# A change to a kernel

A Trainium2 kernel in Tile. Each change is traced through the code before it is run; then its result is given, and at the end why.

## The inputs

From the reference program:

~~~python
D_MODEL = 2048
BATCH = 1
SEQ = 256
DEPTH = 1
N_MEM = 256
HG_HEADS = 16
HG_KDIM = 128
HG_VDIM = 128
D_HG = HG_HEADS * HG_KDIM
D_HG_V = HG_HEADS * HG_VDIM
M2_HEADS = 32
M2_HEADDIM = 64
D_M2 = M2_HEADS * M2_HEADDIM
M2_GROUPS = 8
M2_DSTATE = 128
M2_CONV = 4
D_XBC = D_M2 + 2 * M2_GROUPS * M2_DSTATE
CHUNK = 64
XA_HEADS = 4
XA_HEADDIM = D_MODEL // XA_HEADS
D_FF = 5632
FFN_CONV = 3
NORM_EPS = 1e-6
M2_NORM_EPS = 1e-5
LB_FLOOR = 1e-30
IN_SPLITS = (D_HG, D_HG, D_HG_V, D_HG_V, D_M2, D_XBC, M2_HEADS, D_MODEL, D_MODEL)
N_IN = D_HG + D_HG + D_HG_V + D_HG_V + D_M2 + D_XBC + M2_HEADS + D_MODEL + D_MODEL
kernel_name = "hybrid_hgrn2_mamba2_gated_xattn_convglu"
_drawn_inputs = setup_inputs
def setup_inputs(seed: int = 0) -> dict:
    key = jax.random.key(seed)
    ks = jax.random.split(key, 32)
    L = DEPTH
    f32 = jnp.float32
    def nrm(k, shape, scale):
        return jax.random.normal(k, shape, f32) * scale
    dt0 = jnp.exp(jax.random.uniform(ks[8], (L, M2_HEADS), f32) * (math.log(0.1) - math.log(0.001))
                  + math.log(0.001))
    return {
        "x": nrm(ks[0], (BATCH, SEQ, D_MODEL), 1.0),
        "mem": nrm(ks[1], (BATCH, N_MEM, D_MODEL), 1.0),
        "mix_norm_g": 1.0 + nrm(ks[2], (L, D_MODEL), 0.02),
        "w_in": nrm(ks[3], (L, D_MODEL, N_IN), D_MODEL ** -0.5),
        "hg_lb_logits": 1.0 + nrm(ks[4], (L, D_HG), 0.3),
        "hg_norm_g": 1.0 + nrm(ks[5], (L, D_HG_V), 0.02),
        "m2_conv_w": nrm(ks[6], (L, M2_CONV, D_XBC), M2_CONV ** -0.5),
        "m2_conv_b": nrm(ks[7], (L, D_XBC), 0.02),
        "m2_dt_bias": dt0 + jnp.log(-jnp.expm1(-dt0)),
        "m2_A_log": jnp.log(jax.random.uniform(ks[9], (L, M2_HEADS), f32, 1.0, 16.0)),
        "m2_D": 1.0 + nrm(ks[10], (L, M2_HEADS), 0.1),
        "m2_norm_g": 1.0 + nrm(ks[11], (L, D_M2), 0.02),
        "w_branch_hg": nrm(ks[12], (L, D_HG_V, D_MODEL), D_HG_V ** -0.5),
        "w_branch_m2": nrm(ks[13], (L, D_M2, D_MODEL), D_M2 ** -0.5),
        "w_out": nrm(ks[14], (L, D_MODEL, D_MODEL), D_MODEL ** -0.5),
        "mem_norm_g": 1.0 + nrm(ks[15], (D_MODEL,), 0.02),
        "xa_norm_g": 1.0 + nrm(ks[16], (L, D_MODEL), 0.02),
        "xa_wq": nrm(ks[17], (L, D_MODEL, D_MODEL), D_MODEL ** -0.5),
        "xa_wkv": nrm(ks[18], (L, D_MODEL, 2 * D_MODEL), D_MODEL ** -0.5),
        "xa_wo": nrm(ks[19], (L, D_MODEL, D_MODEL), D_MODEL ** -0.5),
        "ffn_norm_g": 1.0 + nrm(ks[20], (L, D_MODEL), 0.02),
        "ffn_w_up": nrm(ks[21], (L, D_MODEL, 2 * D_FF), D_MODEL ** -0.5),
        "ffn_conv_w": nrm(ks[22], (L, FFN_CONV, D_FF), FFN_CONV ** -0.5),
        "ffn_conv_b": nrm(ks[23], (L, D_FF), 0.02),
        "ffn_w_down": nrm(ks[24], (L, D_FF, D_MODEL), D_FF ** -0.5),
        "final_norm_g": 1.0 + nrm(ks[25], (D_MODEL,), 0.02),
    }
def setup_inputs(seed=0):
    import zlib
    import numpy as np
    out = dict(_drawn_inputs(seed))
    spreads = {}
    factors = {'hg_norm_g': 5.746,
     'm2_conv_b': 4.096,
     'm2_norm_g': 6.069,
     'mem_norm_g': 8.0,
     'xa_norm_g': 8.0,
     'ffn_norm_g': 4.325,
     'ffn_conv_b': 6.233,
     'final_norm_g': 2.725}
    for name, (base, spread) in spreads.items():
        noise = np.random.default_rng([zlib.crc32(name.encode()), seed]).standard_normal(out[name].shape)
        drawn = base * np.exp(spread * noise) if base else spread * noise
        out[name] = __import__('jax').numpy.asarray(drawn.astype(out[name].dtype))
    for name, factor in factors.items():
        out[name] = (out[name] * factor).astype(out[name].dtype)
    return out
~~~

## The kernel

This version passes the check below.

~~~python
from contextlib import ExitStack
import numpy as np
import concourse.bass as bass
import concourse.tile as tile
from concourse import mybir
from concourse._compat import with_exitstack
F32 = mybir.dt.float32
F32R = mybir.dt.float32r
I32 = mybir.dt.int32
U8 = mybir.dt.uint8
AF = mybir.ActivationFunctionType
ALU = mybir.AluOpType
AX = mybir.AxisListType
PSUM = bass.MemoryType.PSUM
DRAM = bass.MemoryType.DRAM
P = 128
T = 256
D = 2048
KD = D // P
FF = 5632
KF = FF // P
FP = 4
FPK = KF // FP
HEADS = 16
GROUPS = 8
EPS = 1e-6
M2_EPS = 1e-5
LN2 = 0.6931471805599453
LEVELS = (1, 2, 4, 8, 16, 32, 64)
PCOLS = {}
_off = 0
for _n, _w in (("mem_g", KD), ("mix_g", KD), ("xa_g", KD), ("ffn_g", KD), ("fin_g", KD),
               ("hg_g", KD), ("m2_g", KD), ("lb", KD), ("m2_cw", 128), ("m2_cb", 32),
               ("m2_d", KD), ("f_cw", KF * 3), ("f_cb", KF), ("dtb", 1), ("alog", 1)):
    PCOLS[_n] = (_off, _w)
    _off += _w
NPAR = _off
SMALL = 5
B = 32
MASKW = SMALL * B
CONSTW = P + T + P + B
@with_exitstack
def hybrid_trunk(ctx, tc, xT, memT, par, cst, msk, w_ka, w_va, w_hg, w_hv, w_ghg, w_bhg, w_dt,
                 w_m2, w_gm2, w_bm2, w_out, w_q, w_o, w_up, w_dn, outT):
    nc = tc.nc
    V, S, G, PE = nc.vector, nc.scalar, nc.gpsimd, nc.tensor
    cp = ctx.enter_context(tc.tile_pool(name="cp", bufs=1))
    dp = ctx.enter_context(tc.tile_pool(name="dp", bufs=1, space=DRAM))
    big = ctx.enter_context(tc.tile_pool(name="big", bufs=1))
    wp = ctx.enter_context(tc.tile_pool(name="wp", bufs=3))
    pj = ctx.enter_context(tc.tile_pool(name="pj", bufs=4, space=PSUM))
    pl = ctx.enter_context(tc.tile_pool(name="pl", bufs=2, space=PSUM))
    pm_ = ctx.enter_context(tc.tile_pool(name="pmisc", bufs=2, space=PSUM))
    nc.scalar.preload_act_table_set("natural_log_exp_and_others")
    order = [w_ka[n] for n in range(KD)]
    for h in range(HEADS):
        if h % 4 == 0:
            order += [w_hv[h // 4, i] for i in range(4)]
        order += [w_hg[h, i] for i in range(3)]
    order += [w_dt[0]] + [w_m2[0, i] for i in range(6)]
    for n in range(KD):
        order += [w_ghg[n], w_bhg[n]]
    for g in range(1, GROUPS):
        order += [w_m2[g, i] for i in range(6)]
    NF = 3
    order += [w_gm2[n] for n in range(NF)]
    for n in range(KD):
        if n + NF < KD:
            order.append(w_gm2[n + NF])
        order.append(w_bm2[n])
    order += [w_out[n] for n in range(KD)]
    order += [w_q[n] for n in range(KD)]
    order += [w_va[g, i] for g in range(4) for i in range(4)]
    order += [w_o[n] for n in range(KD)]
    order += [w_up[c, i] for c in range(KF) for i in range(2)]
    order += [w_dn[n, i] for n in range(KD) for i in range(FP)]
    AHEAD = 2
    WB = 5
    ready = []
    state = {"issued": 0, "used": 0}
    def halves(w, c, d):
        raw, cols, parts = w
        half = (cols // 256) * 128
        a, b = (0, half) if c < half else (half, cols)
        if c == a:
            hi = wp.tile([P, 1024], F32R, name="hi", bufs=WB)
            lo = wp.tile([P, 1024], F32R, name="lo", bufs=WB)
            parts.append((a, b, hi, lo))
        _, _, hi, lo = parts[-1]
        S.copy(out=hi[:, c - a:d - a], in_=raw[:, c:d])
        V.tensor_tensor(out=lo[:, c - a:d - a], in0=raw[:, c:d],
                        in1=hi[:, c - a:d - a].bitcast(F32), op=ALU.subtract)
    def fetch(pool=wp, name="raw", bufs=3):
        src = order[state["issued"]]
        state["issued"] += 1
        w = (pool.tile([P, 2048], F32, name=name, bufs=bufs), src.shape[1], [])
        return src, w
    def issue():
        src, w = fetch()
        cols = w[1]
        nc.sync.dma_start(out=w[0][:, 0:cols], in_=src)
        half = (cols // 256) * 128
        halves(w, 0, half)
        halves(w, half, cols)
        ready.append(w[2])
    background = []
    def step():
        for gen in list(background):
            if next(gen, False) is False:
                background.remove(gen)
    def drain():
        while background:
            step()
    def prefetch(ahead):
        while state["issued"] < min(state["used"] + ahead, len(order)):
            issue()
    def weights():
        step()
        prefetch(1 + AHEAD)
        state["used"] += 1
        return viewer(ready.pop(0))
    def viewer(parts):
        def view(j, width):
            for a, b, hi, lo in parts:
                if a <= j * width < b:
                    o = j * width - a
                    return hi[:, o:o + width], lo[:, o:o + width]
        return view
    def mm_pair(ps, w, j, hl, first, last):
        wh, wl = w(j, P)
        if last:
            PE.matmul(ps[:, 0:T], lhsT=wl, rhs=hl[:, 0:T], start=False, stop=False)
            PE.matmul(ps, lhsT=wh, rhs=hl, start=first, stop=True)
        else:
            PE.matmul(ps, lhsT=wh, rhs=hl, start=first, stop=False)
            PE.matmul(ps[:, 0:T], lhsT=wl, rhs=hl[:, 0:T], start=False, stop=False)
    def mm_three(ps, w, j, hl, first, last):
        wh, wl = w(j, P)
        PE.matmul(ps[:, 0:T], lhsT=wh, rhs=hl[:, 0:T], start=first, stop=False)
        PE.matmul(ps[:, 0:T], lhsT=wh, rhs=hl[:, T:2 * T], start=False, stop=False)
        PE.matmul(ps[:, 0:T], lhsT=wl, rhs=hl[:, 0:T], start=False, stop=last)
    def project(hl):
        w = weights()
        ps = pj.tile([P, 512], F32, name="proj")
        for k in range(KD):
            mm_pair(ps, w, k, hl[:, k, :], k == 0, k == KD - 1)
        return ps
    def project_tok(hl):
        ps = [pj.tile([P, 512], F32, name="proj") for _ in range(2)]
        for i in range(4):
            w = weights()
            for j in range(4):
                k = 4 * i + j
                wh, wl = w(j, 512)
                for g in range(2):
                    x1 = hl[:, k, g * P:(g + 1) * P]
                    x2 = hl[:, k, T + g * P:T + (g + 1) * P]
                    PE.matmul(ps[g], lhsT=x1, rhs=wh, start=(k == 0), stop=False)
                    PE.matmul(ps[g], lhsT=x1, rhs=wl, start=False, stop=False)
                    PE.matmul(ps[g], lhsT=x2, rhs=wh, start=False, stop=(k == KD - 1))
        return ps
    def join(pool, ps, out):
        tmp = pool.tile([P, T], F32, name="jt", bufs=2)
        S.copy(out=tmp, in_=ps[:, T:2 * T])
        V.tensor_tensor(out=out, in0=ps[:, 0:T], in1=tmp, op=ALU.add)
    def join_add(pool, ps, res, out):
        tmp = pool.tile([P, T], F32, name="jt", bufs=2)
        V.tensor_tensor(out=out, in0=ps[:, 0:T], in1=res, op=ALU.add)
        S.copy(out=tmp, in_=ps[:, T:2 * T])
        V.tensor_tensor(out=out, in0=out, in1=tmp, op=ALU.add)
    def split_scaled(dst, src, g):
        S.activation(out=dst[:, 0:T], in_=src, func=AF.Copy, scale=g)
        V.scalar_tensor_tensor(out=dst[:, T:2 * T], in0=src, scalar=g, in1=dst[:, 0:T].bitcast(F32),
                               op0=ALU.mult, op1=ALU.subtract)
    def split(dst, src):
        S.copy(out=dst[:, 0:T], in_=src)
        V.tensor_tensor(out=dst[:, T:2 * T], in0=src, in1=dst[:, 0:T].bitcast(F32), op=ALU.subtract)
    def rsqrt(out, ps, scale, eps_t):
        S.activation(out=out, in_=ps, func=AF.Ln, bias=eps_t, scale=scale)
        S.activation(out=out, in_=out, func=AF.Exp, scale=-0.5)
    def sumsq(pool, acc, src, first):
        if first:
            S.activation(out=acc, in_=src, func=AF.Square)
        else:
            sq = pool.tile([P, T], F32, name="sq", bufs=2)
            S.activation(out=sq, in_=src, func=AF.Square)
            V.tensor_tensor(out=acc, in0=acc, in1=sq, op=ALU.add)
    def row_rsqrt(pool, out, acc):
        ps = pm_.tile([P, 512], F32, name="misc")
        PE.matmul(ps[:, 0:T], lhsT=ones, rhs=acc, start=True, stop=True)
        rsqrt(out, ps[:, 0:T], 1.0 / D, eps_t)
    def col_rsqrt(out, acc):
        ps = pm_.tile([P, 512], F32, name="misc")
        for g in range(2):
            PE.matmul(ps[:, g:g + 1], lhsT=acc[:, g * P:(g + 1) * P], rhs=ones[:, 0:1],
                      start=True, stop=True)
        rsqrt(out, ps[:, 0:2], 1.0 / D, eps_t)
    s1 = big.tile([P, KD, 512], F32R, name="s1")
    s2 = big.tile([P, KD, 512], F32R, name="s2")
    par_t = cp.tile([P, NPAR], F32, name="par_t")
    cst_t = cp.tile([P, CONSTW], F32, name="cst_t")
    msk_t = cp.tile([P, MASKW], U8, name="msk_t")
    ones = cp.tile([P, P], F32, name="ones")
    eps_t = cp.tile([P, 1], F32, name="eps_t")
    eps2_t = cp.tile([P, 1], F32, name="eps2_t")
    G.memset(ones, 1.0)
    G.memset(eps_t, EPS)
    G.memset(eps2_t, M2_EPS)
    def pc(name, i=0, n=1):
        o, _ = PCOLS[name]
        return par_t[:, o + i:o + i + n]
    eye = cst_t[:, 0:P]
    smask = cst_t[:, P:P + T]
    tri = cst_t[:, P + T:P + T + P]
    eyeb = cst_t[:, P + T + P:CONSTW]
    kT_d = dp.tile([P, KD, T], F32, name="kT_d")
    h2_d = dp.tile([P, KD, T], F32, name="h2_d")
    cum_d = dp.tile([32, T], F32, name="cum_d")
    r_mc = cp.tile([P, 2], F32, name="r_mc")
    with tc.tile_pool(name="st", bufs=1) as st:
        mraw = st.tile([P, KD, T], F32, name="mraw")
        xraw = big.tile([P, KD, T], F32, name="h")
        mski = st.tile([P, MASKW], I32, name="mski")
        macc = st.tile([P, T], F32, name="macc")
        xacc = st.tile([P, T], F32, name="xacc")
        r_mb = st.tile([P, T], F32, name="r_mb")
        r_xb = st.tile([P, T], F32, name="r_xb")
        nc.sync.dma_start(out=par_t[:, 0:8 * KD], in_=par[:, 0:8 * KD])
        first = [fetch(st, "raw0", 3) for _ in range(3)]
        pss = [pj.tile([P, 512], F32, name="proj") for _ in first]
        for k0, k1 in ((0, 2), (2, 4), (4, 8), (8, 12), (12, 16)):
            nc.sync.dma_start(out=mraw[:, k0:k1, :], in_=memT[:, k0:k1, :])
            for src, w in first:
                nc.sync.dma_start(out=w[0][:, P * k0:P * k1], in_=src[:, P * k0:P * k1])
            for k in range(k0, k1):
                split_scaled(s1[:, k, :], mraw[:, k, :], pc("mem_g", k))
            for (_, w), ps in zip(first, pss):
                halves(w, P * k0, P * k1)
                for k in range(k0, k1):
                    mm_pair(ps, viewer(w[2]), k, s1[:, k, :], k == 0, k == KD - 1)
            for k in range(k0, k1):
                sumsq(st, macc, mraw[:, k, :], k == 0)
        state["used"] = len(first)
        prefetch(AHEAD)
        for n in range(KD):
            ps = pss[n] if n < len(pss) else project(s1)
            if n == 0:
                row_rsqrt(st, r_mb, macc)
                col_rsqrt(r_mc, macc)
            if 3 <= n < 7:
                k = 4 * n - 12
                nc.sync.dma_start(out=xraw[:, k:k + 4, :], in_=xT[:, k:k + 4, :])
            if n == 7:
                nc.sync.dma_start(out=par_t[:, 8 * KD:NPAR], in_=par[:, 8 * KD:NPAR])
                nc.sync.dma_start(out=cst_t, in_=cst)
                nc.sync.dma_start(out=mski, in_=msk)
            if 4 <= n < 8:
                for k in range(4 * n - 16, 4 * n - 12):
                    sumsq(st, xacc, xraw[:, k, :], k == 0)
            if n == 7:
                row_rsqrt(st, r_xb, xacc)
            if 7 <= n < 15:
                for k in (2 * n - 14, 2 * n - 13):
                    u = st.tile([P, T], F32, name="u", bufs=2)
                    V.scalar_tensor_tensor(out=u, in0=xraw[:, k, :], scalar=pc("mix_g", k),
                                           in1=r_xb, op0=ALU.mult, op1=ALU.mult)
                    split(s2[:, k, :], u)
            kt = st.tile([P, T], F32, name="kt", bufs=2)
            join(st, ps, kt)
            V.tensor_tensor(out=kt, in0=kt, in1=r_mb, op=ALU.mult)
            nc.sync.dma_start(out=kT_d[:, n, :], in_=kt)
        V.tensor_copy(out=msk_t, in_=mski)
        lb = st.tile([P, 4, KD], F32, name="lb")
        V.tensor_tensor(out=lb[:, 0], in0=pc("lb", 0, KD), in1=pc("lb", 0, KD), op=ALU.subtract)
        S.activation(out=lb[:, 0], in_=lb[:, 0], func=AF.Exp)
        V.reciprocal(out=lb[:, 1], in_=lb[:, 0])
        V.tensor_tensor(out=lb[:, 0], in0=lb[:, 0], in1=lb[:, 1], op=ALU.mult)
        V.tensor_tensor(out=lb[:, 1], in0=lb[:, 0], in1=lb[:, 0], op=ALU.subtract)
        qsc = cp.tile([P, KD], F32, name="qsc")
        V.tensor_scalar(out=qsc, in0=lb[:, 1], scalar1=-(P ** -0.5), scalar2=P ** -0.5,
                        op0=ALU.mult, op1=ALU.add)
        V.tensor_scalar(out=lb[:, 2], in0=lb[:, 1], scalar1=1e-30, scalar2=2.0 ** 60,
                        op0=ALU.max, op1=ALU.mult)
        S.activation(out=lb[:, 3], in_=lb[:, 2], func=AF.Ln)
        lnl = cp.tile([P, KD], F32, name="lnl")
        nlnl = cp.tile([P, KD], F32, name="nlnl")
        V.tensor_scalar(out=lnl, in0=lb[:, 3], scalar1=-60.0 * LN2, scalar2=None, op0=ALU.add)
        V.tensor_scalar(out=nlnl, in0=lnl, scalar1=-1.0, scalar2=None, op0=ALU.mult)
    pm = big.tile([P, KD, T], F32, name="h")
    mx = ctx.enter_context(ExitStack())
    mp = mx.enter_context(tc.tile_pool(name="mp", bufs=1))
    ab = [mp.tile([P, 3 * P], F32, name=f"a{i}") for i in range(2)]
    for a in ab:
        G.memset(a, 0.0)
    def softplus_neg_abs(x, w, absolute=False):
        if not absolute:
            S.activation(out=w, in_=x, func=AF.Abs)
            x = w
        S.activation(out=w, in_=x, func=AF.Exp, scale=-1.0)
        S.activation(out=w, in_=w, func=AF.Ln, bias=1.0)
    def free(t, off, dims):
        return bass.AP(t.tensor, t.offset + off, [list(t.ap[0])] + [list(d) for d in dims])
    vtok = {}
    def hg_project(h):
        if h % 4 == 0:
            ps = project_tok(s2)
            v = mp.tile([P, 2, 512], F32, name="vc", bufs=2)
            for g in range(2):
                S.copy(out=v[:, g, :], in_=ps[g])
            vtok["v"] = v
        v = vtok["v"]
        kq = mp.tile([P, 2, T], F32, name="kq", bufs=2)
        zz = mp.tile([P, 2, T], F32, name="sz", bufs=2)
        ps = project(s2)
        tmp = mp.tile([P, T], F32, name="jt", bufs=2)
        S.activation(out=tmp, in_=ps[:, T:2 * T], func=AF.Copy, scale=qsc[:, h:h + 1])
        V.scalar_tensor_tensor(out=kq[:, 1, :], in0=ps[:, 0:T], scalar=qsc[:, h:h + 1], in1=tmp,
                               op0=ALU.mult, op1=ALU.add)
        ps = project(s2)
        join(mp, ps, zz[:, 0, :])
        ps = project(s2)
        join(mp, ps, zz[:, 1, :])
        return kq, zz, v
    def hg_scan(h, kq, zz, v):
        hv = (h % 4) * P
        w = mp.tile([P, 3, T], F32, name="w", bufs=1)
        S.activation(out=w[:, 0:2, :], in_=zz, func=AF.Abs)
        S.activation(out=w[:, 2, :], in_=zz[:, 0, :], func=AF.Abs, bias=nlnl[:, h:h + 1])
        softplus_neg_abs(w, w, absolute=True)
        lf = mp.tile([P, T], F32, name="lf", bufs=1)
        V.tensor_scalar(out=lf, in0=zz[:, 0, :], scalar1=lnl[:, h:h + 1], scalar2=0.0,
                        op0=ALU.max, op1=ALU.min)
        V.tensor_tensor(out=lf, in0=lf, in1=w[:, 0, :], op=ALU.subtract)
        V.tensor_tensor(out=lf, in0=lf, in1=w[:, 2, :], op=ALU.add)
        bb = mp.tile([P, 2, T], F32, name="bb", bufs=1)
        V.tensor_tensor_scan(out=bb[:, 1, :], data0=smask, data1=lf, initial=0.0,
                             op0=ALU.mult, op1=ALU.add)
        S.mul(out=bb[:, 0, :], in_=bb[:, 1, :], mul=-1.0)
        t = mp.tile([P, T], F32, name="t", bufs=1)
        V.scalar_tensor_tensor(out=t, in0=zz[:, 0, :], scalar=0.0, in1=w[:, 0, :],
                               op0=ALU.max, op1=ALU.add)
        S.activation(out=kq[:, 0, :], in_=t, func=AF.Exp, scale=-1.0)
        so = mp.tile([P, T], F32, name="so", bufs=2)
        V.scalar_tensor_tensor(out=so, in0=zz[:, 1, :], scalar=0.0, in1=w[:, 1, :],
                               op0=ALU.min, op1=ALU.subtract)
        S.activation(out=so, in_=so, func=AF.Exp)
        l1 = mp.tile([P, P], F32, name="l1", bufs=1)
        S.activation(out=l1, in_=lf[:, 1:T:2], func=AF.Exp)
        e = [mp.tile([P, 3, T], F32, name=f"e{j}", bufs=1) for j in range(2)]
        lev = {hw: e[i // 3][:, i % 3, :] for i, hw in enumerate(LEVELS[1:])}
        for j in range(2):
            for hw in LEVELS[1 + 3 * j:4 + 3 * j]:
                nb = T // (2 * hw)
                V.tensor_tensor(out=lev[hw].rearrange("p (n c i) -> p n c i", c=2, i=hw),
                                in0=free(bb, 0, [(2 * hw, nb), (T + hw, 2), (1, hw)]),
                                in1=free(bb, hw - 1, [(2 * hw, nb), (T, 2), (0, hw)]),
                                op=ALU.subtract)
            S.activation(out=e[j], in_=e[j], func=AF.Exp)
        ec = mp.tile([P, T], F32, name="ec", bufs=1)
        S.activation(out=ec[:, 0:P], in_=bb[:, 0, 0:P], func=AF.Exp, bias=bb[:, 1, P - 1:P])
        S.activation(out=ec[:, P:T], in_=bb[:, 1, P:T], func=AF.Exp)
        yield True
        V.tensor_tensor(out=l1, in0=l1, in1=kq[:, 1, 1:T:2], op=ALU.mult)
        for hw in LEVELS[1:]:
            nb = T // (2 * hw)
            ev = lev[hw].rearrange("p (n c i) -> p n c i", c=2, i=hw)
            V.tensor_tensor(out=ev, in0=ev, in1=free(kq, 0, [(2 * hw, nb), (T + hw, 2), (1, hw)]),
                            op=ALU.mult)
        ecv = ec.rearrange("p (c i) -> p c i", c=2)
        V.tensor_tensor(out=ecv, in0=ecv, in1=free(kq, 0, [(T + P, 2), (1, P)]), op=ALU.mult)
        yield True
        a = ab[h % 2]
        lp = pl.tile([P, 512], F32, name="lev")
        for blk in range(P // B):
            rows = slice(blk * B, (blk + 1) * B)
            for g in range(2):
                t0 = g * P + blk * B
                k_ = kq[:, 0, t0:t0 + B]
                PE.matmul(lp[rows, g * B:(g + 1) * B], lhsT=k_, rhs=kq[:, 1, t0:t0 + B],
                          start=True, stop=True)
                PE.matmul(lp[rows, 2 * B + g * B // 2:2 * B + (g + 1) * B // 2], lhsT=k_,
                          rhs=l1[:, t0 // 2:(t0 + B) // 2], start=True, stop=True)
                for i, hw in enumerate(LEVELS[1:SMALL]):
                    o = 3 * B + (2 * i + g) * B
                    PE.matmul(lp[rows, o:o + B], lhsT=lev[hw][:, t0:t0 + B],
                              rhs=lev[hw][:, t0:t0 + B], start=True, stop=True)
        sm = mp.tile([P, 2, B], F32, name="sm", bufs=1)
        V.tensor_tensor(out=sm, in0=lp[:, 0:2 * B].rearrange("p (g t) -> p g t", g=2),
                        in1=free(eyeb, 0, [(0, 2), (1, B)]), op=ALU.mult)
        V.copy_predicated(out=sm[:, :, 1:B:2], mask=free(msk_t, 1, [(0, 2), (2, B // 2)]),
                          data=lp[:, 2 * B:3 * B].rearrange("p (g t) -> p g t", g=2))
        for i in range(1, SMALL):
            o = B + 2 * i * B
            V.copy_predicated(out=sm, mask=free(msk_t, i * B, [(0, 2), (1, B)]),
                              data=lp[:, o:o + 2 * B].rearrange("p (g t) -> p g t", g=2))
        yield True
        ps = pm_.tile([P, 512], F32, name="misc")
        for g in range(2):
            for s0 in (0, 2 * B):
                t0 = g * P + s0
                PE.matmul(ps[s0:s0 + B, g * B:(g + 1) * B], lhsT=lev[32][:, t0:t0 + B],
                          rhs=lev[32][:, t0 + B:t0 + 2 * B], start=True, stop=True)
            t0 = g * P
            PE.matmul(ps[0:2 * B, P + 2 * g * B:P + 2 * (g + 1) * B],
                      lhsT=lev[64][:, t0:t0 + 2 * B], rhs=lev[64][:, t0 + 2 * B:t0 + 4 * B],
                      start=True, stop=True)
        PE.matmul(ps[:, T:3 * P], lhsT=ec[:, 0:P], rhs=ec[:, P:T], start=True, stop=True)
        for blk in range(P // B):
            rows = slice(blk * B, (blk + 1) * B)
            V.tensor_copy(out=free(a[rows, :], blk * B, [(2 * P, 2), (1, B)]), in_=sm[rows])
        for s0 in (0, 2 * B):
            rows = slice(s0, s0 + B)
            V.tensor_copy(out=free(a[rows, :], s0 + B, [(2 * P, 2), (1, B)]),
                          in_=ps[rows, 0:2 * B].rearrange("p (g t) -> p g t", g=2))
        V.tensor_copy(out=free(a[0:2 * B, :], 2 * B, [(2 * P, 2), (1, 2 * B)]),
                      in_=ps[0:2 * B, P:T].rearrange("p (g t) -> p g t", g=2))
        S.copy(out=a[:, P:2 * P], in_=ps[:, T:3 * P])
        yield True
        ps = pm_.tile([P, 512], F32, name="misc")
        PE.matmul(ps[:, 0:T], lhsT=v[:, 0, hv:hv + P], rhs=a[:, 0:T], start=True, stop=False)
        PE.matmul(ps[:, P:T], lhsT=v[:, 1, hv:hv + P], rhs=a[:, T:3 * P], start=False, stop=True)
        V.tensor_tensor(out=so, in0=ps[:, 0:T], in1=so, op=ALU.mult)
        sq = mp.tile([P, T], F32, name="sq", bufs=2)
        S.activation(out=sq, in_=so, func=AF.Square)
        yield True
        ps = pm_.tile([P, 512], F32, name="misc")
        PE.matmul(ps[:, 0:T], lhsT=ones, rhs=sq, start=True, stop=True)
        r = mp.tile([P, T], F32, name="r", bufs=1)
        rsqrt(r, ps[:, 0:T], 1.0 / P, eps_t)
        V.scalar_tensor_tensor(out=so, in0=so, scalar=pc("hg_g", h), in1=r,
                               op0=ALU.mult, op1=ALU.mult)
        split(yh[:, h, :], so)
    yh = big.tile([P, KD, 512], F32R, name="s1")
    for h in range(HEADS):
        background.append(hg_scan(h, *hg_project(h)))
    dt_tok = cp.tile([P, 2, 32], F32, name="dt_tok")
    cum_tok = cp.tile([P, 2, 32], F32, name="cum_tok")
    def m2_dt():
        ps = project(s2)
        raw = mp.tile([P, T], F32, name="t", bufs=1)
        join(mp, ps, raw)
        V.tensor_scalar(out=raw[0:32], in0=raw[0:32], scalar1=pc("dtb")[0:32], scalar2=None,
                        op0=ALU.add)
        w = mp.tile([P, T], F32, name="lf", bufs=1)
        softplus_neg_abs(raw[0:32], w[0:32])
        V.scalar_tensor_tensor(out=raw[0:32], in0=raw[0:32], scalar=0.0, in1=w[0:32],
                               op0=ALU.max, op1=ALU.add)
        an = mp.tile([P, 1], F32, name="sq", bufs=2)
        S.activation(out=an[0:32], in_=pc("alog")[0:32], func=AF.Exp)
        V.tensor_scalar(out=w[0:32], in0=raw[0:32], scalar1=an[0:32], scalar2=-1.0,
                        op0=ALU.mult, op1=ALU.mult)
        one = mp.tile([P, T], F32, name="ec", bufs=1)
        V.memset(one[0:32], 1.0)
        cum = mp.tile([P, T], F32, name="so", bufs=2)
        V.tensor_tensor_scan(out=cum[0:32], data0=one[0:32], data1=w[0:32], initial=0.0,
                             op0=ALU.mult, op1=ALU.add)
        nc.sync.dma_start(out=cum_d, in_=cum[0:32])
        ps = pm_.tile([P, 512], F32, name="misc")
        for g in range(2):
            PE.transpose(ps[:, 32 * g:32 * g + 32], raw[0:32, g * P:(g + 1) * P], eye[0:32, 0:32])
            PE.transpose(ps[:, 64 + 32 * g:96 + 32 * g], cum[0:32, g * P:(g + 1) * P],
                         eye[0:32, 0:32])
        V.tensor_copy(out=dt_tok, in_=ps[:, 0:64].rearrange("p (g h) -> p g h", g=2))
        V.tensor_copy(out=cum_tok, in_=ps[:, 64:128].rearrange("p (g h) -> p g h", g=2))
    def m2_chunk(g, i):
        return 2 * g + i if i < 2 else (16 + g if i == 2 else 24 + g)
    def m2_project(g):
        sz = mp.tile([P, 6, T], F32, name="sz", bufs=2)
        cb = mp.tile([P, 4, T], F32, name="vc", bufs=2)
        nc.sync.dma_start(out=cb, in_=cum_d[4 * g:4 * g + 4, :].partition_broadcast(P))
        for i in range(4):
            c = m2_chunk(g, i)
            ps = project(s2)
            raw = mp.tile([P, T], F32, name="t", bufs=1)
            join(mp, ps, raw)
            o = sz[:, i, :]
            S.activation(out=o, in_=raw, func=AF.Identity, bias=pc("m2_cb", c),
                         scale=pc("m2_cw", 4 * c + 3))
            for s in range(1, 4):
                V.scalar_tensor_tensor(out=o[:, s:T], in0=raw[:, 0:T - s],
                                       scalar=pc("m2_cw", 4 * c + 3 - s), in1=o[:, s:T],
                                       op0=ALU.mult, op1=ALU.add)
        silu(sz[:, 0:4, :], 4)
        for i in range(4, 6):
            ps = project(s2)
            join(mp, ps, sz[:, i, :])
        return sz, cb
    def silu(x, n):
        w = mp.tile([P, 4, T], F32, name="w", bufs=1)[:, 0:n, :]
        softplus_neg_abs(x, w)
        V.scalar_tensor_tensor(out=w, in0=x, scalar=0.0, in1=w, op0=ALU.min, op1=ALU.subtract)
        S.activation(out=w, in_=w, func=AF.Exp)
        V.tensor_tensor(out=x, in0=x, in1=w, op=ALU.mult)
    def m2_scan(g, sz, cb):
        silu(sz[:, 4:6, :], 2)
        lm = [mp.tile([P, 2, 3 * P], F32, name=f"e{j}", bufs=1) for j in range(2)]
        for j in range(4):
            hd = 4 * g + j
            l = lm[j // 2][:, j % 2, :]
            V.tensor_scalar(out=l[:, 0:T], in0=cb[:, j, :], scalar1=cum_tok[:, 0, hd:hd + 1],
                            scalar2=0.0, op0=ALU.subtract, op1=ALU.min)
            V.tensor_scalar(out=l[:, T:3 * P], in0=cb[:, j, P:T],
                            scalar1=cum_tok[:, 1, hd:hd + 1], scalar2=0.0,
                            op0=ALU.subtract, op1=ALU.min)
        for j in range(2):
            S.activation(out=lm[j], in_=lm[j], func=AF.Exp)
        yield True
        yield True
        bm, cm = sz[:, 2, :], sz[:, 3, :]
        ps = pm_.tile([P, 512], F32, name="misc")
        PE.matmul(ps[:, 0:T], lhsT=bm[:, 0:P], rhs=cm, start=True, stop=True)
        PE.matmul(ps[:, T:3 * P], lhsT=bm[:, P:T], rhs=cm[:, P:T], start=True, stop=True)
        cbm = ab[g % 2]
        own = [(2 * P, 2), (1, P)]
        V.tensor_tensor(out=free(cbm, 0, own), in0=free(ps, 0, own),
                        in1=free(tri, 0, [(0, 2), (1, P)]), op=ALU.mult)
        S.copy(out=cbm[:, P:T], in_=ps[:, P:T])
        for j in range(2):
            V.tensor_tensor(out=lm[j], in0=lm[j], in1=free(cbm, 0, [(0, 2), (1, 3 * P)]),
                            op=ALU.mult)
        tp = pl.tile([P, 512], F32, name="lev")
        for q in range(2):
            for i in range(2):
                PE.transpose(tp[:, q * T + i * P:q * T + (i + 1) * P],
                             sz[:, i, q * P:(q + 1) * P], eye)
        xd = mp.tile([P, 2, T], F32, name="bb", bufs=1)
        V.tensor_tensor(out=xd.rearrange("p q (h c) -> p q h c", c=64),
                        in0=tp.rearrange("p (q h c) -> p q h c", q=2, c=64),
                        in1=free(dt_tok, 4 * g, [(32, 2), (1, 4), (0, 64)]), op=ALU.mult)
        yield True
        yp = pm_.tile([P, 512], F32, name="misc")
        for j in range(4):
            rows = slice(64 * (j % 2), 64 * (j % 2) + 64)
            o = (j // 2) * T
            PE.matmul(yp[rows, o:o + T], lhsT=xd[:, 0, 64 * j:64 * j + 64], rhs=lm[j // 2][:, j % 2, 0:T],
                      start=True, stop=False)
            PE.matmul(yp[rows, o + P:o + T], lhsT=xd[:, 1, 64 * j:64 * j + 64],
                      rhs=lm[j // 2][:, j % 2, T:3 * P], start=False, stop=True)
        y = mp.tile([P, 2, T], F32, name="kq", bufs=2)
        for i in range(2):
            V.scalar_tensor_tensor(out=y[:, i, :], in0=sz[:, i, :], scalar=pc("m2_d", 2 * g + i),
                                   in1=yp[:, i * T:(i + 1) * T], op0=ALU.mult, op1=ALU.add)
        V.tensor_tensor(out=y, in0=y, in1=sz[:, 4:6, :], op=ALU.mult)
        sq = mp.tile([P, 2, T], F32, name="bb", bufs=1)
        S.activation(out=sq, in_=y, func=AF.Square)
        V.tensor_tensor(out=sq[:, 0, :], in0=sq[:, 0, :], in1=sq[:, 1, :], op=ALU.add)
        yield True
        ps = pm_.tile([P, 512], F32, name="misc")
        PE.matmul(ps[:, 0:T], lhsT=ones, rhs=sq[:, 0, :], start=True, stop=True)
        r = mp.tile([P, T], F32, name="r", bufs=1)
        rsqrt(r, ps[:, 0:T], 1.0 / T, eps2_t)
        for i in range(2):
            V.scalar_tensor_tensor(out=y[:, i, :], in0=y[:, i, :], scalar=pc("m2_g", 2 * g + i),
                                   in1=r, op0=ALU.mult, op1=ALU.mult)
            split(ym[:, 2 * g + i, :], y[:, i, :])
    def gate(pool_tag, bufs):
        ps = project(s2)
        z = mp.tile([P, T], F32, name="r", bufs=1)
        join(mp, ps, z)
        s = mp.tile([P, T], F32, name=pool_tag, bufs=bufs)
        softplus_neg_abs(z, s)
        V.scalar_tensor_tensor(out=s, in0=z, scalar=0.0, in1=s, op0=ALU.min, op1=ALU.subtract)
        S.activation(out=s, in_=s, func=AF.Exp)
        return s
    m2_dt()
    scan = m2_scan(0, *m2_project(0))
    for n in range(KD):
        sg = gate("gs", NF + 1)
        if n == KD - 2:
            background.append(scan)
        ps = project(yh)
        t = mp.tile([P, T], F32, name="t", bufs=1)
        join(mp, ps, t)
        V.tensor_tensor(out=pm[:, n, :], in0=t, in1=sg, op=ALU.mult)
    ym = big.tile([P, KD, 512], F32R, name="s1")
    for g in range(1, GROUPS):
        background.append(m2_scan(g, *m2_project(g)))
    sgs = [gate("gs", NF + 1) for n in range(NF)]
    for n in range(KD):
        if n + NF < KD:
            sgs.append(gate("gs", NF + 1))
        ps = project(ym)
        t = mp.tile([P, T], F32, name="t", bufs=1)
        join(mp, ps, t)
        V.tensor_tensor(out=t, in0=t, in1=sgs[n], op=ALU.mult)
        V.tensor_tensor(out=pm[:, n, :], in0=pm[:, n, :], in1=t, op=ALU.add)
    mg = big.tile([P, KD, 512], F32R, name="s2")
    for n in range(KD):
        split(mg[:, n, :], pm[:, n, :])
    drain()
    mx.close()
    xp = ctx.enter_context(ExitStack())
    ap = xp.enter_context(tc.tile_pool(name="ap", bufs=1))
    h1 = big.tile([P, KD, T], F32, name="h")
    u2 = big.tile([P, KD, 512], F32R, name="s1")
    acc = ap.tile([P, T], F32, name="acc", bufs=2)
    kT = ap.tile([P, KD, T], F32, name="kT")
    nc.sync.dma_start(out=kT, in_=kT_d)
    for n in range(KD):
        if n % 2 == 0:
            xr = ap.tile([P, 2, T], F32, name="xr", bufs=2)
            nc.sync.dma_start(out=xr, in_=xT[:, n:n + 2, :])
        ps = project(mg)
        join_add(ap, ps, xr[:, n % 2, :], h1[:, n, :])
        split_scaled(u2[:, n, :], h1[:, n, :], pc("xa_g", n))
        sumsq(ap, acc, h1[:, n, :], n == 0)
    r_qc = ap.tile([P, 2], F32, name="r_qc")
    col_rsqrt(r_qc, acc)
    qs_c = ap.tile([P, 2], F32, name="qs_c")
    V.tensor_scalar(out=qs_c, in0=r_qc, scalar1=512.0 ** -0.5, scalar2=None, op0=ALU.mult)
    m2s = big.tile([P, KD, 512], F32R, name="s2")
    pTs = []
    def attend(h, qT):
        yield True
        prs = []
        for g in range(2):
            ps = pm_.tile([P, 512], F32, name="misc")
            for c in range(4):
                PE.matmul(ps[:, 0:T], lhsT=qT[:, c, g * P:(g + 1) * P], rhs=kT[:, 4 * h + c, :],
                          start=(c == 0), stop=(c == 3))
            mxv = ap.tile([P, 4], F32, name="mxv", bufs=2)
            V.tensor_reduce(out=mxv[:, 0:1], in_=ps[:, 0:T], axis=AX.X, op=ALU.max)
            V.tensor_scalar(out=mxv[:, 1:2], in0=mxv[:, 0:1], scalar1=qs_c[:, g:g + 1],
                            scalar2=-1.0, op0=ALU.mult, op1=ALU.mult)
            pr = ap.tile([P, T], F32, name="pr", bufs=2)
            S.activation(out=pr, in_=ps[:, 0:T], func=AF.Exp, bias=mxv[:, 1:2],
                         scale=qs_c[:, g:g + 1], accum_out=mxv[:, 2:3])
            V.reciprocal(out=mxv[:, 3:4], in_=mxv[:, 2:3])
            V.tensor_scalar(out=pr, in0=pr, scalar1=mxv[:, 3:4], scalar2=None, op0=ALU.mult)
            prs.append(pr)
        yield True
        pT = ap.tile([P, 2, T], F32, name="pT", bufs=4)
        for g in range(2):
            tp = pl.tile([P, 512], F32, name="lev")
            for m in range(2):
                PE.transpose(tp[:, m * P:(m + 1) * P], prs[g][:, m * P:(m + 1) * P], eye)
            S.copy(out=pT[:, :, g * P:(g + 1) * P], in_=tp[:, 0:T].rearrange("p (m t) -> p m t", m=2))
        pTs.append(pT)
    def weigh(h, v):
        for c in range(4):
            ps = pm_.tile([P, 512], F32, name="misc")
            for m in range(2):
                PE.matmul(ps[:, 0:T], lhsT=v[:, m, c * P:(c + 1) * P], rhs=pTs[h][:, m, :],
                          start=(m == 0), stop=(m == 1))
            o = ap.tile([P, T], F32, name="o", bufs=2)
            V.tensor_copy(out=o, in_=ps[:, 0:T])
            split(oh[:, 4 * h + c, :], o)
            if c == 1:
                yield True
    for h in range(4):
        qT = ap.tile([P, 4, T], F32, name="qT", bufs=2)
        for c in range(4):
            k = 4 * h + c
            if c % 2 == 0:
                mr = ap.tile([P, 2, T], F32, name="xr", bufs=2)
                nc.sync.dma_start(out=mr, in_=memT[:, k:k + 2, :])
            ps = project(u2)
            join(ap, ps, qT[:, c, :])
            split_scaled(m2s[:, k, :], mr[:, c % 2, :], pc("mem_g", k))
        background.append(attend(h, qT))
    oh = big.tile([P, KD, 512], F32R, name="s1")
    for h in range(4):
        ps = project_tok(m2s)
        v = ap.tile([P, 2, 512], F32, name="va", bufs=2)
        for g in range(2):
            S.activation(out=v[:, g, :], in_=ps[g], func=AF.Copy, scale=r_mc[:, g:g + 1])
        background.append(weigh(h, v))
    drain()
    u3 = big.tile([P, KD, 512], F32R, name="s2")
    acc = ap.tile([P, T], F32, name="acc", bufs=2)
    for n in range(KD):
        ps = project(oh)
        join_add(ap, ps, h1[:, n, :], h1[:, n, :])
        nc.sync.dma_start(out=h2_d[:, n, :], in_=h1[:, n, :])
        split_scaled(u3[:, n, :], h1[:, n, :], pc("ffn_g", n))
        sumsq(ap, acc, h1[:, n, :], n == 0)
    r_f = cp.tile([P, T], F32, name="r_f")
    row_rsqrt(ap, r_f, acc)
    xp.close()
    fp = ctx.enter_context(tc.tile_pool(name="fp", bufs=1))
    ha = fp.tile([P, KF - 24, 512], F32R, name="ha")
    hb = big.tile([P, 8, 512], F32R, name="h")
    hc = big.tile([P, KD, 512], F32R, name="s1")
    hid = [ha[:, i, :] for i in range(KF - 24)] + [hc[:, i, :] for i in range(KD)] \
        + [hb[:, i, :] for i in range(8)]
    for c in range(KF):
        ps = project(u3)
        g = fp.tile([P, T], F32, name="g", bufs=1)
        join(fp, ps, g)
        V.tensor_tensor(out=g, in0=g, in1=r_f, op=ALU.mult)
        gc = fp.tile([P, T], F32, name="gc", bufs=2)
        S.activation(out=gc, in_=g, func=AF.Identity, bias=pc("f_cb", c), scale=pc("f_cw", 3 * c + 2))
        for s in range(1, 3):
            V.scalar_tensor_tensor(out=gc[:, s:T], in0=g[:, 0:T - s],
                                   scalar=pc("f_cw", 3 * c + 2 - s), in1=gc[:, s:T],
                                   op0=ALU.mult, op1=ALU.add)
        S.activation(out=gc, in_=gc, func=AF.Gelu)
        V.tensor_tensor(out=gc, in0=gc, in1=r_f, op=ALU.mult)
        ps = project(u3)
        up = fp.tile([P, T], F32, name="up", bufs=1)
        join(fp, ps, up)
        V.tensor_tensor(out=gc, in0=gc, in1=up, op=ALU.mult)
        split(hid[c], gc)
    h3 = big.tile([P, KD, T], F32, name="s2")
    acc = fp.tile([P, T], F32, name="acc")
    for n in range(KD):
        last = n == KD - 1
        hr = fp.tile([P, T], F32, name="hr", bufs=2)
        nc.sync.dma_start(out=hr, in_=h2_d[:, n, :])
        ps = pj.tile([P, 512], F32, name="proj")
        for i in range(FP):
            w = weights()
            for j in range(FPK):
                k = i * FPK + j
                if last:
                    mm_three(ps, w, j, hid[k], k == 0, k == KF - 1)
                else:
                    mm_pair(ps, w, j, hid[k], k == 0, k == KF - 1)
        t = fp.tile([P, T], F32, name="gc", bufs=2)
        if last:
            V.tensor_tensor(out=t, in0=ps[:, 0:T], in1=hr, op=ALU.add)
        else:
            join_add(fp, ps, hr, t)
        if n == 1:
            with tc.tile_critical():
                nc.scalar.preload_act_table_set("natural_log_exp_and_others")
                sq = fp.tile([P, T], F32, name="sq", bufs=2)
                S.activation(out=sq, in_=t, func=AF.Square)
            V.tensor_tensor(out=acc, in0=acc, in1=sq, op=ALU.add)
        elif not last:
            sumsq(fp, acc, t, n == 0)
        else:
            sq = fp.tile([P, T], F32, name="sq", bufs=2)
            S.activation(out=sq, in_=t, func=AF.Square)
        V.tensor_scalar(out=h3[:, n, :], in0=t, scalar1=pc("fin_g", n), scalar2=None, op0=ALU.mult)
    ps = pm_.tile([P, 512], F32, name="misc")
    PE.matmul(ps[:, 0:T], lhsT=ones, rhs=acc, start=True, stop=False)
    PE.matmul(ps[:, 0:T], lhsT=ones, rhs=sq, start=False, stop=True)
    rsqrt(r_f, ps[:, 0:T], 1.0 / D, eps_t)
    n = 0
    for i, m in enumerate((1, 1, 2, 2, 2, 2, 2, 2, 2)):
        V.tensor_tensor(out=h3[:, n:n + m, :], in0=h3[:, n:n + m, :],
                        in1=free(r_f, 0, [(0, m), (1, T)]), op=ALU.mult)
        (nc.sync, nc.scalar)[i % 2].dma_start(out=outT[:, n:n + m, :], in_=h3[:, n:n + m, :])
        n += m
def _cols(w):
    k, n = w.shape
    return np.ascontiguousarray(
        w.reshape(k // P, P, n // P, P).transpose(2, 1, 0, 3)).reshape(n // P, P, k)
def _toks(w):
    k, n = w.shape
    return np.ascontiguousarray(
        w.reshape(4, k // (4 * P), P, n // 512, 512).transpose(3, 0, 2, 1, 4)
    ).reshape(n // 512, 4, P, 2048)
def _vec(v):
    return np.asarray(v).reshape(-1, P).T
def _tokens(x):
    return np.ascontiguousarray(np.asarray(x).reshape(T, KD, P).transpose(2, 1, 0))
def _layout(inp):
    f = np.float32
    w_in = inp["w_in"][0]
    cut = lambda a, n: w_in[:, a:a + n]
    hg = np.stack([_cols(cut(0, 2048)), _cols(cut(2048, 2048)), _cols(cut(6144, 2048))], 1)
    z = _cols(cut(8192, 2048)).reshape(GROUPS, 2, P, 2048)
    xs = _cols(cut(10240, 2048)).reshape(GROUPS, 2, P, 2048)
    b = _cols(cut(12288, 1024))[:, None]
    c = _cols(cut(13312, 1024))[:, None]
    dt = np.zeros((D, P), f)
    dt[:, :32] = cut(14336, 32)
    wkv = inp["xa_wkv"][0]
    up = _cols(inp["ffn_w_up"][0])
    dn = inp["ffn_w_down"][0].reshape(FP, FPK, P, KD, P).transpose(3, 0, 2, 1, 4)
    par = np.zeros((P, NPAR), f)
    def put(name, a):
        o, w = PCOLS[name]
        par[:a.shape[0], o:o + w] = a
    put("mix_g", _vec(inp["mix_norm_g"][0]))
    put("mem_g", _vec(inp["mem_norm_g"]))
    put("xa_g", _vec(inp["xa_norm_g"][0]))
    put("ffn_g", _vec(inp["ffn_norm_g"][0]))
    put("fin_g", _vec(inp["final_norm_g"]))
    put("hg_g", _vec(inp["hg_norm_g"][0]))
    put("m2_g", _vec(inp["m2_norm_g"][0]))
    put("lb", _vec(inp["hg_lb_logits"][0]))
    put("m2_cw", inp["m2_conv_w"][0].T.reshape(32, P, 4).transpose(1, 0, 2).reshape(P, 128))
    put("m2_cb", _vec(inp["m2_conv_b"][0]))
    put("m2_d", _vec(np.repeat(inp["m2_D"][0], 64)))
    put("f_cw", inp["ffn_conv_w"][0].T.reshape(KF, P, 3).transpose(1, 0, 2).reshape(P, KF * 3))
    put("f_cb", _vec(inp["ffn_conv_b"][0]))
    put("dtb", inp["m2_dt_bias"][0].reshape(32, 1))
    put("alog", inp["m2_A_log"][0].reshape(32, 1))
    i = np.arange(P)
    cst = np.zeros((P, CONSTW), f)
    cst[:, 0:P] = np.eye(P, dtype=f)
    cst[:, P:P + T] = 1.0
    cst[:, P + P] = 0.0
    tri = (i[:, None] <= i[None, :]).astype(f)
    cst[:, P + T:P + T + P] = tri
    cst[:, P + T + P:] = np.tile(np.eye(B, dtype=f), (P // B, 1))
    s, t = (i % B)[:, None], np.arange(B)[None, :]
    msk = np.concatenate([(s // (2 * w) == t // (2 * w)) & (s % (2 * w) < w) & (t % (2 * w) >= w)
                          for w in LEVELS[:SMALL]], 1).astype(np.int32)
    return {
        "xT": _tokens(inp["x"]), "memT": _tokens(inp["mem"]), "par": par, "cst": cst, "msk": msk,
        "w_ka": _cols(wkv[:, :D]), "w_va": _toks(wkv[:, D:]),
        "w_hg": hg, "w_hv": _toks(cut(4096, 2048)), "w_ghg": _cols(cut(14368, 2048)),
        "w_bhg": _cols(inp["w_branch_hg"][0]), "w_dt": _cols(dt),
        "w_m2": np.concatenate([xs, b, c, z], 1), "w_gm2": _cols(cut(16416, 2048)),
        "w_bm2": _cols(inp["w_branch_m2"][0]), "w_out": _cols(inp["w_out"][0]),
        "w_q": _cols(inp["xa_wq"][0]), "w_o": _cols(inp["xa_wo"][0]),
        "w_up": np.stack([up[:KF], up[KF:]], 1),
        "w_dn": np.ascontiguousarray(dn).reshape(KD, FP, P, FPK * P),
    }
def kernel(**inputs):
    import concourse.bacc as _bacc
    from concourse.bass_utils import run_bass_kernel_spmd as _run
    arrays = _layout({k: np.asarray(v) for k, v in inputs.items()})
    nc = _bacc.Bacc("TRN2", target_bir_lowering=False, num_devices=1)
    args, feed = [], {}
    for name, a in arrays.items():
        feed[f"in_{name}"] = np.ascontiguousarray(a)
        args.append(nc.dram_tensor(f"in_{name}", a.shape, mybir.dt.from_np(a.dtype),
                                   kind="ExternalInput").ap())
    out = nc.dram_tensor("outT", (P, KD, T), F32, kind="ExternalOutput").ap()
    with tile.TileContext(nc) as tc:
        hybrid_trunk(tc, *args, out)
    r = _run(nc, [feed], core_ids=[0])
    return np.asarray(r.results[0]["outT"]).transpose(2, 1, 0).reshape(1, T, D)
~~~

## The check

Each version is built for the chip and then run in the instruction-level simulator with its race detector on. The run must end, and the outputs must be finite and agree with the reference within bounds. A version can fail by a data race, a semaphore race, a deadlock, NaN or inf, wrong values, a read of memory that it has not written, or a refusal by the build. The simulator fills memory that was never written with NaN and refuses most reads of bytes that still belong to an earlier tile. Tile gives a tile its slot at its first write; tiles of one tag take their slots in the order in which the code first writes them, while other ready work may be reordered; a deadlock over slots is found when the kernel is built.

## Change 1, to the kernel above

~~~diff
--- before.py
+++ after.py
@@ -497,13 +497,12 @@
         for j in range(4):
             hd = 4 * g + j
             l = lm[j // 2][:, j % 2, :]
-            V.tensor_scalar(out=l[:, 0:T], in0=cb[:, j, :], scalar1=cum_tok[:, 0, hd:hd + 1],
-                            scalar2=0.0, op0=ALU.subtract, op1=ALU.min)
-            V.tensor_scalar(out=l[:, T:3 * P], in0=cb[:, j, P:T],
-                            scalar1=cum_tok[:, 1, hd:hd + 1], scalar2=0.0,
-                            op0=ALU.subtract, op1=ALU.min)
+            S.activation(out=l[:, 0:T], in_=cb[:, j, :], func=AF.Relu, scale=-1.0,
+                         bias=cum_tok[:, 0, hd:hd + 1])
+            S.activation(out=l[:, T:3 * P], in_=cb[:, j, P:T], func=AF.Relu, scale=-1.0,
+                         bias=cum_tok[:, 1, hd:hd + 1])
         for j in range(2):
-            S.activation(out=lm[j], in_=lm[j], func=AF.Exp)
+            S.activation(out=lm[j], in_=lm[j], func=AF.Exp, scale=-1.0)
         yield True
         yield True
         bm, cm = sz[:, 2, :], sz[:, 3, :]
~~~

### Trace

1. The diff has one hunk, inside `m2_scan`.
- Two `V.tensor_scalar` (subtract, then min with 0) become two `S.activation` with `AF.Relu`, `scale=-1.0` and a pointer bias from `cum_tok`. They write `lm` (tags `e0`, `e1`, pool `mp`, bufs 1, [128, 2, 384] fp32) and read `cb` (tag `vc`, bufs 2) and `cum_tok` ([128, 2, 32], pool `cp`).
- The `AF.Exp` over `lm[j]` gains `scale=-1.0`.
- No PSUM bank, manual semaphore, tile or shape is added.

2. Is the value the same? The Trainium skill, "ScalarE: Activation LUTs", states that an activation computes func(scale·in + bias), the affine part as one fused multiply-add with a single rounding. Let c = `cb` and k = `cum_tok`.
- Old: l = min(c − k, 0), then exp(l).
- New: l = max(k − c, 0), then exp(−l). Since −max(k − c, 0) = min(c − k, 0), the exponent agrees.
- Multiplying by −1 is exact, so fl(k − c) = −fl(c − k).
- c = −5, k = −2: old −3; new relu(3) = 3, exp(−3).
- c = −2, k = −5: old 0; new relu(−3) = 0, exp(−0) = 1.
- c = k: 1 in both versions.
The same page gives relu a budget of 1 ULP, far inside fp32 noise for this exponent.

3. Can inf or NaN arise? `cum` is a running sum of −dt·A, and A = exp(`alog`) is at most 16, so |cum| over 256 tokens reaches hundreds or a few thousand. Relu of that is finite and non-negative. The argument of Exp is then ≤ 0, so the result lies in [0, 1]. The masked triangle holds 1, and `tri` zeroes it through `cbm`; no inf·0 forms.

4. Indices by hand.
- g = 0: hd = 0..3. j = 0 writes `lm[0][:, 0, 0:256]` from `cb[:, 0, :]` (256 wide) and `lm[0][:, 0, 256:384]` from `cb[:, 0, 128:256]` (128 wide). j = 1 fills `lm[0][:, 1, :]`; j = 2, 3 fill `lm[1]`.
- g = 3: hd = 12..15.
- g = 7: hd = 28..31, and the slice `31:32` is inside the 32 columns.
All 768 columns of each `lm[j]` are written before the Exp reads the whole tile.

5. Who writes the inputs before the read? `V.tensor_copy(out=cum_tok, in_=ps[:, 64:128]...)` in `m2_dt()` writes all 128 partitions × 64 values, and `m2_dt()` is called before `m2_project(0)`. `cb` is filled by `nc.sync.dma_start(out=cb, in_=cum_d[4 * g:4 * g + 4, :].partition_broadcast(P))`, which follows the store to `cum_d`. Both reads now come from ScalarE; Tile derives the waits from the tile access history, and `m2_scan` sits outside the only `tile_critical`.

6. Are the operands legal? Input, output and bias are fp32 SBUF starting at partition 0. `cum_tok[:, 0, hd:hd + 1]` is a [128, 1] view at byte offset 4·hd, or 128 + 4·hd for index 1, so it is element-aligned. The page cited in step 2 allows scale and bias each as an immediate or a [128,1] pointer. The mixed form, immediate scale with pointer bias, also appears in `rsqrt` with `bias=eps_t, scale=scale`. `Relu` is listed among the activation functions.

7. Is Relu in the active table? That page warns that a function missing from the active set gives wrong values silently. It also states that relu is filler in every set, so `natural_log_exp_and_others`, preloaded at the top, holds it. No table switch falls between the Relus and the Exp.

8. Neighbours on ScalarE. Before the Relus: the Abs, Exp, Ln, Exp of `silu(sz[:, 4:6, :], 2)`, on tag `w`, a different tile. After them: the Exp on `lm[j]`, now a same-engine read of what Relu wrote. FIFO issue alone does not make that safe; the dependency is a RAW on `lm[j]`, which Tile tracks per tile and gives a wait. The removed VectorE ops carried only generated waits (on `cb`, `cum_tok`, and the slot of `e0`/`e1`), which move to the new writers.

9. Can the slots deadlock? The first write of `lm[j]` now happens on ScalarE and needs the previous `e{j}` tile released.
- g = 0: the scan starts at n = 14 of the gate loop. The last `hg_scan` needs six steps and got them during the 7 projections of `m2_dt` and `m2_project(0)`, so its PE reads are traced earlier.
- g ≥ 1: `m2_scan` has four yields and ends on its fifth step; `m2_project(g + 1)` makes six `weights()` calls. Scan g's `yp` matmuls, the last readers of `lm`, are traced before scan g+1 starts.
- `cb` is last read by these Relus; its slot is next wanted by the DMA of g+2, traced later.
Each of these waits points backward in trace order, and no cycle forms through them.

10. No fault was found: the arithmetic is equivalent, bounded and fully written, and space is unchanged. The riskiest new access is the ScalarE read of `cum_tok` as bias, closed by the `V.tensor_copy(out=cum_tok, ...)` in `m2_dt()`, traced before any scan. The forecast is a pass.

Verdict before the run: it passes the check (chance of passing: 94 in 100).

### Result

The version passed the check.

## Why change 1 passed

A near version produced NaN or inf:

~~~text
NonfiniteError: dt.float32@vc_8035_set+640:[[1024, 128], [1, 128]]_acted has 2 nonfinite elements, 0.01220703125%
~~~

From that version to this one:

~~~diff
--- before.py
+++ after.py
@@ -435,5 +435,5 @@
         background.append(hg_scan(h, *hg_project(h)))
     dt_tok = cp.tile([P, 2, 32], F32, name="dt_tok")
-    ncum_tok = cp.tile([P, 2, 32], F32, name="ncum_tok")
+    cum_tok = cp.tile([P, 2, 32], F32, name="cum_tok")
     def m2_dt():
         ps = project(s2)
@@ -462,6 +462,5 @@
                          eye[0:32, 0:32])
         V.tensor_copy(out=dt_tok, in_=ps[:, 0:64].rearrange("p (g h) -> p g h", g=2))
-        V.tensor_scalar(out=ncum_tok, in0=ps[:, 64:128].rearrange("p (g h) -> p g h", g=2),
-                        scalar1=-1.0, scalar2=None, op0=ALU.mult)
+        V.tensor_copy(out=cum_tok, in_=ps[:, 64:128].rearrange("p (g h) -> p g h", g=2))
     def m2_chunk(g, i):
         return 2 * g + i if i < 2 else (16 + g if i == 2 else 24 + g)
@@ -499,7 +498,10 @@
             hd = 4 * g + j
             l = lm[j // 2][:, j % 2, :]
-            S.activation(out=l[:, 0:T], in_=cb[:, j, :], func=AF.Exp, bias=ncum_tok[:, 0, hd:hd + 1])
-            S.activation(out=l[:, T:3 * P], in_=cb[:, j, P:T], func=AF.Exp,
-                         bias=ncum_tok[:, 1, hd:hd + 1])
+            S.activation(out=l[:, 0:T], in_=cb[:, j, :], func=AF.Relu, scale=-1.0,
+                         bias=cum_tok[:, 0, hd:hd + 1])
+            S.activation(out=l[:, T:3 * P], in_=cb[:, j, P:T], func=AF.Relu, scale=-1.0,
+                         bias=cum_tok[:, 1, hd:hd + 1])
+        for j in range(2):
+            S.activation(out=lm[j], in_=lm[j], func=AF.Exp, scale=-1.0)
         yield True
         yield True
@@ -514,7 +516,6 @@
         S.copy(out=cbm[:, P:T], in_=ps[:, P:T])
         for j in range(2):
-            V.scalar_tensor_tensor(out=lm[j], in0=lm[j], scalar=1.0,
-                                   in1=free(cbm, 0, [(0, 2), (1, 3 * P)]),
-                                   op0=ALU.min, op1=ALU.mult)
+            V.tensor_tensor(out=lm[j], in0=lm[j], in1=free(cbm, 0, [(0, 2), (1, 3 * P)]),
+                            op=ALU.mult)
         tp = pl.tile([P, 512], F32, name="lev")
         for q in range(2):
~~~

The risk is the order of clamp and exponential in `m2_scan`. `cum` never rises along tokens, since each term is −dt·exp(`alog`). So `cb` − `cum_tok` is positive where the column token precedes the partition token, and it can exceed the largest argument for which exp stays finite in fp32.

The deciding rule comes from the code's arithmetic: bound the exponent before `AF.Exp`. `func=AF.Relu, scale=-1.0` with the `cum_tok` bias gives max(k − c, 0), with c = `cb` and k = `cum_tok`. `S.activation(out=lm[j], in_=lm[j], func=AF.Exp, scale=-1.0)` then sees min(c − k, 0), as the old `op1=ALU.min` provided, and yields [0, 1]. The form func(scale·in + bias) is stated in the Trainium skill, "ScalarE: Activation LUTs".

The near version ran `func=AF.Exp, bias=ncum_tok[...]` on `cb` unclamped and left `op0=ALU.min` for afterwards. Its message names tag `vc`, partition step 1024 (4 × 256) and a 128 × 128 block; 2 of 16384 is 0.0122%. Offset 640 = 2 × 256 + 128 fits `cb[:, 2, P:T]`, the input of the second activation at j = 2. That unclamped Exp can overflow only in the masked triangle, where c − k is positive.

The later min with 1.0 would likely have turned +inf into 1 before `cbm` multiplied it (not run); the simulator stopped at the intermediate. Neither run says anything about a chip.

The trace in hindsight. Steps 2 and 3 decided it: relu(k − c) followed by exp(−l) equals exp(min(c − k, 0)), so the Exp argument is never positive. The near version's message shows this bound was the real risk. Step 3's size of |cum| was an estimate from the input ranges. Step 8 rested on Tile's generated waits, which are not printed; the pass under the race detector settles that doubt for the simulator, and the successful build settles step 9's slot question. Step 7's claim that Relu sits in the preloaded table set rests on the skill page; the chip was not run.

To carry over. When a masked decay term exp(c − k) is rewritten or moved to ScalarE, check the sign and size of the exponent over the whole tile, masked entries included, and confirm the clamp still acts before the Exp rather than after it.
